# A change to a kernel

A Trainium2 kernel in Tile. Each change is traced through the code before it is run; then its result is given, and at the end why.

## The inputs

From the reference program:

~~~python
D_MODEL = 1024
BATCH = 1
SEQ = 256
DEPTH = 1
HEAD_DIM = 64
SB_HEADS = 8
SB_WIDTH = SB_HEADS * HEAD_DIM
RWKV_HEADS = 8
RWKV_WIDTH = RWKV_HEADS * HEAD_DIM
DECAY_RANK = 64
ICLR_RANK = 64
GATE_RANK = 128
RWKV_COLS = 3 * RWKV_WIDTH + DECAY_RANK + ICLR_RANK + GATE_RANK
IN_COLS = 3 * SB_WIDTH + RWKV_COLS + 2 * D_MODEL
PLE_DIM = 256
N_EXPERTS = 32
TOP_K = 4
EXPERT_HIDDEN = D_MODEL
SWIGLU_LIMIT = 7.0
SWIGLU_ALPHA = 1.702
Q_BLOCK = 128
MOE_BLOCK = 256
RMS_EPS = 1e-5
GN_EPS = 64e-5
kernel_name = "hybrid_stickbreak_rwkv7_moe_block"
_drawn_inputs = setup_inputs
def setup_inputs(seed: int = 0) -> dict:
    key = jax.random.key(seed)
    ks = jax.random.split(key, 32)
    L, D, E, F = DEPTH, D_MODEL, N_EXPERTS, EXPERT_HIDDEN
    nrm = lambda k, shape, s: jax.random.normal(k, shape, jnp.float32) * s
    return {
        "x": nrm(ks[0], (BATCH, SEQ, D), 1.0),
        "p": nrm(ks[1], (L, BATCH, SEQ, PLE_DIM), 1.0),
        "mix_norm_g": 1.0 + nrm(ks[2], (L, D), 0.02),
        "w_in": nrm(ks[3], (L, D, IN_COLS), D ** -0.5),
        "rwkv_mu": jax.random.uniform(ks[4], (L, RWKV_COLS), jnp.float32),
        "rwkv_w0": jax.random.uniform(ks[5], (L, RWKV_WIDTH), jnp.float32, -4.0, 1.0),
        "rwkv_w_up": nrm(ks[6], (L, DECAY_RANK, RWKV_WIDTH), 0.5 * DECAY_RANK ** -0.5),
        "rwkv_a0": nrm(ks[7], (L, RWKV_WIDTH), 0.1),
        "rwkv_a_up": nrm(ks[8], (L, ICLR_RANK, RWKV_WIDTH), ICLR_RANK ** -0.5),
        "rwkv_g_up": nrm(ks[9], (L, GATE_RANK, RWKV_WIDTH), GATE_RANK ** -0.5),
        "rwkv_k_k": 0.85 + nrm(ks[10], (L, RWKV_WIDTH), 0.05),
        "rwkv_k_a": 1.0 + nrm(ks[11], (L, RWKV_WIDTH), 0.05),
        "rwkv_r_k": nrm(ks[12], (L, RWKV_HEADS, HEAD_DIM), 0.1),
        "rwkv_lnx_w": 1.0 + nrm(ks[13], (L, RWKV_WIDTH), 0.02),
        "rwkv_lnx_b": nrm(ks[14], (L, RWKV_WIDTH), 0.01),
        "w_out_a": nrm(ks[15], (L, SB_WIDTH, D), SB_WIDTH ** -0.5),
        "w_out_b": nrm(ks[16], (L, RWKV_WIDTH, D), RWKV_WIDTH ** -0.5),
        "w_out": nrm(ks[17], (L, D, D), D ** -0.5),
        "ffn_norm_g": 1.0 + nrm(ks[18], (L, D), 0.02),
        "router_w": nrm(ks[19], (L, D, E), D ** -0.5),
        "router_b": nrm(ks[20], (L, E), 0.01),
        "exp_w1": nrm(ks[21], (L, E, D, 2 * F), D ** -0.5),
        "exp_b1": nrm(ks[22], (L, E, 2 * F), 0.01),
        "exp_w2": nrm(ks[23], (L, E, F, D), F ** -0.5),
        "exp_b2": nrm(ks[24], (L, E, D), 0.01),
        "ple_norm_g": 1.0 + nrm(ks[25], (L, D), 0.02),
        "ple_gate_w": nrm(ks[26], (L, D, D), D ** -0.5),
        "ple_proj_w": nrm(ks[27], (L, PLE_DIM, D), PLE_DIM ** -0.5),
        "final_norm_g": 1.0 + nrm(ks[28], (D,), 0.02),
    }
def setup_inputs(seed=0):
    import zlib
    import numpy as np
    out = dict(_drawn_inputs(seed))
    spreads = {}
    factors = {'rwkv_lnx_w': 2.733,
     'rwkv_lnx_b': 8.764,
     'exp_b1': 8.0,
     'exp_b2': 8.0,
     'ple_norm_g': 47.72,
     'final_norm_g': 7.513}
    for name, (base, spread) in spreads.items():
        noise = np.random.default_rng([zlib.crc32(name.encode()), seed]).standard_normal(out[name].shape)
        drawn = base * np.exp(spread * noise) if base else spread * noise
        out[name] = __import__('jax').numpy.asarray(drawn.astype(out[name].dtype))
    for name, factor in factors.items():
        out[name] = (out[name] * factor).astype(out[name].dtype)
    return out
~~~

## The kernel

This version passes the check below. Parts that the changes do not touch are left out, as marked.

~~~python
import math
from contextlib import ExitStack
import concourse.bass as bass
import concourse.tile as tile
from concourse import mybir
from concourse.bass import ds
from concourse._compat import with_exitstack
F32 = mybir.dt.float32
F32R = mybir.dt.float32r
I32 = mybir.dt.int32
U32 = mybir.dt.uint32
AF = mybir.ActivationFunctionType
OP = mybir.AluOpType
AX = mybir.AxisListType
PSUM = bass.MemoryType.PSUM
P = 128
D = 1024
KT = 8
S = 256
TB = 2
NE = 32
TOPK = 4
CAP = 64
SBW = 512
GN_EPS = 64e-5
# ... lines 26 to 32 stand in the diff
    tc: tile.TileContext,
    x, p, mix_norm_g, w_in, rwkv_mu, rwkv_w0, rwkv_w_up, rwkv_a0, rwkv_a_up,
    rwkv_g_up, rwkv_k_k, rwkv_k_a, rwkv_r_k, rwkv_lnx_w, rwkv_lnx_b,
    w_out_a, w_out_b, w_out, ffn_norm_g, router_w, router_b,
    exp_w1, exp_b1, exp_w2, exp_b2, ple_norm_g, ple_gate_w, ple_proj_w,
    final_norm_g, out,
    dbg=None, stop=99,
):
    nc = tc.nc
    V, A, G, PE = nc.vector, nc.scalar, nc.gpsimd, nc.tensor
    if dbg is None:
        dbg = lambda name, ap_: None
# ... lines 45 to 48 left out
    cst = ctx.enter_context(tc.tile_pool(name="cst", bufs=1))
    stream = ctx.enter_context(tc.tile_pool(name="stream", bufs=2))
    small = ctx.enter_context(tc.tile_pool(name="small", bufs=2))
    def mm(o, l, r, start, stop):
        PE.matmul(o, l, r, start=start, stop=stop)
    pro = ExitStack()
    gpool = pro.enter_context(tc.tile_pool(name="gpool", bufs=1, side="right"))
    apB = pro.enter_context(tc.tile_pool(name="apB", bufs=1, side="right"))
    apool_cm = ExitStack()
    ap_ = apool_cm.enter_context(tc.tile_pool(name="apool", bufs=1))
    x_sb = ap_.tile([P, TB, D], F32, tag="AR", name="x_sb")
    xv = x.rearrange("(tb q) d -> q tb d", q=P)
    for tb in range(TB):
# ... lines 62 to 65 left out
    def put_rows(key, ap, n):
        COL[key] = row[0]
        (A if key == "mix" else G).dma_start(prow[row[0]:row[0] + n, :], ap.rearrange("(n q) -> n q", q=P))
# ... lines 69 to 72 left out
    put_rows("a0", rwkv_a0[0], 4)
    put_rows("kk", rwkv_k_k[0], 4)
    put_rows("ka", rwkv_k_a[0], 4)
    put_rows("rk", rwkv_r_k[0].rearrange("h n -> (h n)"), 4)
    put_rows("lw", rwkv_lnx_w[0], 4)
    put_rows("lb", rwkv_lnx_b[0], 4)
    put_rows("ple", ple_norm_g[0], 8)
    put_rows("ffn", ffn_norm_g[0], 8)
    NROW = row[0]
    assert NROW == 66
    def load_piece(src, shape, pool=None):
# ... lines 84 to 92 stand in the diff
                wl.rearrange("q (a b) -> q a b", b=shape[1]))
    w_in_v = w_in.rearrange("(kt q) c -> q kt c", q=P)
    d0 = ap_.tile([P, P], F32, tag="d0", name="d0")
    G.iota(d0, pattern=[[1, P]], base=0, channel_multiplier=-1,
           allow_small_or_imprecise_dtypes=True)
    ident = cst.tile([P, P], F32, name="ident")
    V.tensor_scalar(ident, d0, 0.0, None, op0=OP.is_equal)
    ones = cst.tile([P, P], F32, name="ones")
    V.memset(ones, 1.0)
    triu = cst.tile([P, P], F32, name="triu")
    V.tensor_scalar(triu, d0, 0.0, None, op0=OP.is_gt)
    iota64 = cst.tile([P, 2, CAP], F32, name="iota64")
    G.iota(iota64, pattern=[[0, 2], [1, CAP]], base=1, channel_multiplier=0,
           allow_small_or_imprecise_dtypes=True)
    iota32 = cst.tile([P, NE], F32, name="iota32")
    G.iota(iota32, pattern=[[1, NE]], base=0, channel_multiplier=0,
           allow_small_or_imprecise_dtypes=True)
    i2 = cst.tile([P, CAP], F32, name="i2")
    V.tensor_tensor(i2, ident[:, 0:64], ident[:, 64:128], op=OP.add)
# ... lines 112 to 114 left out
    V.tensor_copy(identr, ident)
    tri_ge = ap_.tile([P, P], F32, tag="tri_ge", name="tri_ge")
    V.tensor_scalar(tri_ge, d0, 0.0, None, op0=OP.is_le)
# ... lines 118 to 124 left out
    V.tensor_tensor(rowi, rowi, coli, op=OP.bitwise_xor)
# ... lines 126 to 128 left out
    V.tensor_scalar(blk, xg, 64.0, None, op0=OP.is_lt)
    ltm = ap_.tile([P, P], F32, tag="e6", name="ltm")
    V.tensor_scalar(ltm, d0, 0.0, None, op0=OP.is_lt)
    V.tensor_tensor(xg, xg, ltm, op=OP.mult)
# ... lines 133 to 135 left out
    for l in range(6):
        V.tensor_tensor(lvl[:, l, :], lvl[:, l, :], lvl[:, l + 1, :], op=OP.subtract)
    V.tensor_tensor(lvl, lvl, ident.unsqueeze(1).to_broadcast([P, 7, P]), op=OP.add)
# ... lines 139 to 142 left out
    V.tensor_scalar(hge, hsel, 0.0, None, op0=OP.is_ge)
    V.scalar_tensor_tensor(hsel, hsel, 64.0, hge, op0=OP.is_lt, op1=OP.mult)
    pps_cm = ExitStack()
    pps = pps_cm.enter_context(tc.tile_pool(name="pps", bufs=2, space=PSUM))
    def bank(tag, bufs):
        return pps.tile([P, 512], F32, tag=tag, name=tag, bufs=bufs)
    def rstd_of(ss, n, scale, eps, tag):
        ms = small.tile([P, n], F32, tag=tag + "m", name=tag + "m")
        V.tensor_scalar(ms, ss, scale, eps, op0=OP.mult, op1=OP.add)
        r = small.tile([P, n], F32, tag=tag + "r", name=tag + "r")
        G.tensor_tensor(r, ms, nhalf[:, 0:n], op=OP.pow)
        return r
    def norm_T(src, junk, gcols, hH, hL, tag):
        ss = small.tile([P, TB], F32, tag="nss", name="nss")
        for tb in range(TB):
            A.activation(junk[tb], src[:, tb, :], AF.Square, accum_out=ss[:, tb:tb + 1])
        rs = rstd_of(ss, TB, 1.0 / D, RMS_EPS, "n")
        for tb in range(TB):
            if tb == 0:
                V.tensor_scalar(junk[tb], src[:, tb, :], rs[:, tb:tb + 1], None, op0=OP.mult)
            else:
                A.activation(junk[tb], src[:, tb, :], AF.Copy, scale=rs[:, tb:tb + 1])
        for k2 in range(4):
            ps = bank(tag, 2)
            for i in range(2):
                for tb in range(TB):
                    kt = 2 * k2 + i
                    PE.transpose(ps[:, i * 256 + tb * 128:i * 256 + (tb + 1) * 128],
                                 junk[tb][:, kt * P:(kt + 1) * P], ident)
            for i in range(2):
                kt = 2 * k2 + i
                pv = ps[:, i * 256:(i + 1) * 256]
                A.activation(hH[:, kt, :], pv, AF.Copy, scale=gcols[:, kt:kt + 1])
                V.scalar_tensor_tensor(hL[:, kt, :], pv, gcols[:, kt:kt + 1], hH[:, kt, :].bitcast(F32),
                                       op0=OP.mult, op1=OP.subtract)
    pc = cst.tile([P, NROW], F32, name="pc")
    psp = bank("z", 2)
    PE.transpose(psp[:, 0:NROW], prow, ident[0:NROW, 0:NROW])
    V.tensor_copy(pc, psp[:, 0:NROW])
    def col(key, i=0, n=1):
        return pc[:, COL[key] + i:COL[key] + i + n]
    omu = ap_.tile([P, 14], F32, tag="omu", name="omu")
    V.tensor_scalar(omu, col("mu", 0, 14), -1.0, 1.0, op0=OP.mult, op1=OP.add)
    oka = ap_.tile([P, 4], F32, tag="oka", name="oka")
    V.tensor_scalar(oka, col("ka", 0, 4), -1.0, 1.0, op0=OP.mult, op1=OP.add)
    def z_T(w, ps):
        wh, wl = w
        for i in range(2):
            o = ps[:, i * 256:(i + 1) * 256]
            cs = slice(i * P, (i + 1) * P)
            for kt in range(KT):
                mm(o, wh[:, kt, cs], hTH[:, kt, :], kt == 0, False)
                mm(o, wh[:, kt, cs], hTL[:, kt, :], False, False)
                mm(o, wl[:, kt, cs], hTH[:, kt, :], False, kt == KT - 1)
                if kt % 4 == 3:
                    yield 0
    def z_tok(w, ps, lH, lL):
        wh, wl = w
        for tb in range(TB):
            o = ps[:, tb * 256:(tb + 1) * 256]
            ts_ = slice(tb * P, (tb + 1) * P)
            for kt in range(KT):
                mm(o, lH[:, kt, ts_], wh[:, kt, :], kt == 0, False)
                mm(o, lL[:, kt, ts_], wh[:, kt, :], False, False)
                mm(o, lH[:, kt, ts_], wl[:, kt, :], False, kt == KT - 1)
                if kt % 4 == 3:
                    yield 0
    def run(gen):
        for _ in gen:
            pass
    def e4(tag):
        return ap_.tile([P, 4, S], F32, tag=tag, name="t_" + tag)
    def flat(t):
        return t.rearrange("q a b -> q (a b)")
    def lerp(ps, dst, m):
        for i in range(2):
            mu = col("mu", m + i)
            pv = ps[:, i * 256:(i + 1) * 256]
            A.activation(dst[:, i, :], pv, AF.Copy, scale=omu[:, m + i:m + i + 1])
            V.scalar_tensor_tensor(dst[:, i, 1:S], pv[:, 0:S - 1], mu, dst[:, i, 1:S],
                                   op0=OP.mult, op1=OP.add)
# ... lines 224 to 230 left out
    def load_next():
        if pos[0] < len(plan):
# ... lines 233 to 240 left out
            st_q.append((load_piece(src, sh), sh))
    def split_next():
        if pos[1] < len(plan):
            pos[1] += 1
            st, sh = st_q.pop(0)
# ... lines 246 to 252 left out
    for _ in range(2):
# ... lines 254 to 266 left out
    ps = bank("z", 2)
# ... lines 268 to 274 left out
        ps = bank("z", 2)
# ... lines 276 to 278 left out
    sg = e4("e4")
    a_t = e4("e5")
    g_t = e4("e6")
    for which in range(3):
        for c in range(2):
            ps = bank("r", 2)
            for i in range(2):
                j = 2 * c + i
                o = ps[:, i * 256:(i + 1) * 256]
                cs = slice(j * P, (j + 1) * P)
# ... lines 289 to 315 left out
    V.tensor_tensor(sg, Lm, sg, op=OP.subtract)
# ... lines 317 to 319 left out
    A.activation(Dk, Lm, AF.Exp, scale=-CDEC)
    Di = e4("e10")
    A.activation(Di, Lm, AF.Exp, scale=CDEC)
    sv = small.tile([P, 4], F32, tag="sv", name="sv")
    A.activation(sv, svx, AF.Exp, scale=-CDEC)
    Dp = e4("e7")
    A.activation(Dp, sg, AF.Exp, scale=-CDEC)
    dbg("@kk", None)
    pss = bank("r", 2)
    for tb in range(TB):
# ... lines 330 to 338 left out
        for tb in range(TB):
# ... lines 340 to 348 left out
        ps = bank("z", 2)
# ... lines 350 to 369 left out
    V.tensor_tensor(kp, kp, k_t, op=OP.mult)
    AR = ap_.tile([P, 4, 2, S], F32, tag="AR", name="AR")
    V.scalar_tensor_tensor(AR[:, :, 0, :], kkn, -1.0, Dp, op0=OP.mult, op1=OP.mult)
    V.tensor_tensor(a_t, kkn, a_t, op=OP.mult)
    V.tensor_tensor(AR[:, :, 1, :], r_t, Dk, op=OP.mult)
    V.tensor_tensor(a_t, a_t, Di, op=OP.mult)
    Bt = a_t
    Kt = Di
    V.tensor_tensor(Kt, kp, Di, op=OP.mult)
# ... lines 379 to 387 left out
    def rwkv_chain():
        gram = {}
        MT, T, TT, X = {}, {}, {}, {}
        for tb in range(TB):
            dbg(f"@gram{tb}", None)
            MT[tb] = ap_.tile([P, 8, P], F32R, tag=("e7", "e14")[tb], name="MT")
            for h in range(8):
                j, pp = divmod(h, 2)
                rows = slice(pp * 64, pp * 64 + 64)
                cs = slice(tb * P, (tb + 1) * P)
# ... lines 398 to 410 left out
        for tb in range(TB):
# ... lines 412 to 440 left out
        for tb in range(TB):
# ... lines 442 to 484 left out
        for tb in range(TB):
# ... lines 486 to 552 left out
        pss = bank("t", 4)
        for tb in range(TB):
# ... lines 555 to 561 left out
        V.tensor_tensor(yc, yc, g_t, op=OP.mult)
# ... lines 563 to 580 left out
        ps = bank("z", 2)
# ... lines 582 to 588 left out
    def att_pair(j, qc, kc, vc):
# ... lines 590 to 592 left out
        t = ap_.tile([P, 2, 384], F32, tag="at", name="at", bufs=1)
        for pp in range(2):
            rows = slice(pp * 64, pp * 64 + 64)
# ... lines 596 to 600 left out
        A.activation(t, t, AF.Exp, scale=-1.0)
        A.activation(t, t, AF.Ln, bias=1.0)
        V.scalar_tensor_tensor(t, z, 0.0, t, op0=OP.max, op1=OP.add)
# ... lines 604 to 621 left out
        ps = bank("r", 2)
# ... lines 623 to 654 left out
    def outproj(key, yH, yL):
        for c in range(2):
            dbg("@oproj", None)
            wh, wl = next_w()
            for c2 in range(2):
                ps = bank("z", 2)
                for i in range(2):
                    o = ps[:, i * 256:(i + 1) * 256]
                    cs = slice((2 * c2 + i) * P, (2 * c2 + i + 1) * P)
                    for j in range(4):
                        mm(o, wh[:, j, cs], yH[:, j, :], j == 0, False)
                        mm(o, wh[:, j, cs], yL[:, j, :], False, False)
                        mm(o, wl[:, j, cs], yH[:, j, :], False, j == 3)
                    yield 0
                gt = gates[key, 2 * c + c2]
                V.tensor_tensor(flat(gt), flat(gt), ps, op=OP.mult)
    def fill_gen():
        box = []
        for n in qkv(0, box):
            yield n
# ... lines 675 to 677 left out
        for n in mix(chain(att_pair(0, *box), att_pair(1, *box)), rest):
            yield n
        for n in rest:
            yield n
        for n in qkv(1, qkv1):
            yield n
        rest = chain(gate_chunk(("b", 0)), gate_chunk(("b", 1)), gate_chunk(("b", 2)), gate_chunk(("b", 3)))
        for n in mix(chain(att_pair(2, *qkv1), att_pair(3, *qkv1)), rest):
            yield n
        for n in rest:
            yield n
        for n in outproj("a", yaH, yaL):
            yield n
    fill = fill_gen()
    for n in rwkv_chain():
        for _ in range(n):
            next(fill, None)
# ... lines 695 to 697 left out
    apool_cm.close()
    ex = ctx.enter_context(tc.tile_pool(name="ex", bufs=1, reuse_waits="tile"))
    acc = ex.tile([P, TB, D], F32, name="acc")
    for tb in range(TB):
        nc.sync.dma_start(acc[:, tb, :], xv[:, tb, :])
    gB = ex.tile([P, D], F32, tag="y", name="gB", bufs=3)
    nc.sync.dma_start(gB, ffn_norm_g[0:1, :].partition_broadcast(P))
    rb = ex.tile([P, NE], F32, name="rb")
    nc.sync.dma_start(rb, router_b[0:1, :].partition_broadcast(P))
    rw = ex.tile([P, KT, NE], F32, name="rw")
    nc.sync.dma_start(rw, router_w[0].rearrange("(kt q) e -> q kt e", q=P))
    V.tensor_tensor(rw, rw, col("ffn", 0, 8).unsqueeze(2).to_broadcast([P, KT, NE]), op=OP.mult)
    mH, mL = [], []
    for c in range(4):
        ga, gb = gates["a", c], gates["b", c]
        V.tensor_tensor(ga, ga, gb, op=OP.add)
        mH.append(gpool.tile([P, 2, S], F32R, tag=f"gm1_{2 * c}", name=f"mH{c}"))
        mL.append(gpool.tile([P, 2, S], F32R, tag=f"gm1_{2 * c + 1}", name=f"mL{c}"))
        A.activation(mH[c], ga, AF.Copy)
        V.tensor_tensor(mL[c], ga, mH[c].bitcast(F32), op=OP.subtract)
    dbg("@wout", None)
    xT = ex.tile([P, KT, S], F32, tag="gu", name="xT")
    xg = [ex.tile([P, D], F32, tag="y", name="xg", bufs=3) for _ in range(TB)]
    ss4 = small.tile([P, TB, 4], F32, tag="ss4", name="ss4")
    lgp = bank("r", 2)
    def after(c):
        pst = bank("t", 4)
        for i in range(2):
            for tb in range(TB):
                PE.transpose(pst[:, i * 256 + tb * P:i * 256 + (tb + 1) * P],
                             acc[:, tb, (2 * c + i) * P:(2 * c + i + 1) * P], ident)
        A.activation(flat(xT[:, 2 * c:2 * c + 2, :]), pst, AF.Copy)
    for c in range(4):
        ps = bank("z", 2)
        cs = slice(c * 256, (c + 1) * 256)
        wh, wl = next_w()
        for tb in range(TB):
            o = ps[:, tb * 256:(tb + 1) * 256]
            ts_ = slice(tb * P, (tb + 1) * P)
            for kt in range(KT):
                lH, lL = mH[kt // 2][:, kt % 2, ts_], mL[kt // 2][:, kt % 2, ts_]
                mm(o, lH, wh[:, kt, :], kt == 0, False)
                mm(o, lL, wh[:, kt, :], False, False)
                mm(o, lH, wl[:, kt, :], False, kt == KT - 1)
        V.tensor_tensor(acc[:, :, cs], acc[:, :, cs], ps.rearrange("q (a b) -> q a b", b=256), op=OP.add)
        for tb in range(TB):
            sqj = ex.tile([P, 256], F32, tag="sqj", name="sqj")
            A.activation(sqj, acc[:, tb, cs], AF.Square, accum_out=ss4[:, tb, c:c + 1])
            G.tensor_tensor(xg[tb][:, cs], acc[:, tb, cs], gB[:, cs], op=OP.mult)
# ... lines 747 to 749 left out
    dbg("x1", acc)
    dbg("@route", None)
    ss = small.tile([P, TB], F32, tag="nss", name="ss2")
    V.tensor_reduce(ss, ss4, axis=AX.X, op=OP.add)
    rs = rstd_of(ss, TB, 1.0 / D, RMS_EPS, "n")
    for tb in range(TB):
        for kt in range(KT):
            mm(lgp[:, tb * NE:(tb + 1) * NE], xT[:, kt, tb * P:(tb + 1) * P], rw[:, kt, :], kt == 0, kt == KT - 1)
    lg = ex.tile([P, TB, NE], F32, name="lg")
    mx = ex.tile([P, TB, 8], F32, name="mx")
    ix = ex.tile([P, TB, 8], U32, name="ix")
    for tb in range(TB):
        V.scalar_tensor_tensor(lg[:, tb, :], lgp[:, tb * NE:(tb + 1) * NE], rs[:, tb:tb + 1], rb,
                               op0=OP.mult, op1=OP.add)
# ... lines 764 to 767 left out
    V.tensor_tensor(gt, mx[:, :, 0:TOPK], mx[:, :, 0:1].to_broadcast([P, TB, TOPK]), op=OP.subtract)
# ... lines 769 to 771 left out
    oh = ex.tile([P, TB * TOPK, NE], F32, name="oh")
    V.tensor_tensor(oh, iota32.unsqueeze(1).to_broadcast([P, TB * TOPK, NE]),
                    ixf.rearrange("q b k -> q (b k)").unsqueeze(2).to_broadcast([P, TB * TOPK, NE]),
                    op=OP.is_equal)
    mask = ex.tile([P, TB, NE], F32, name="mask")
    V.tensor_reduce(mask, oh.rearrange("q (b k) e -> q b e k", k=TOPK), axis=AX.X, op=OP.add)
    rkp = bank("r", 2)
    mm(rkp[:, 0:NE], triu, mask[:, 0, :], True, True)
    mm(rkp[:, NE:2 * NE], triu, mask[:, 1, :], True, False)
    mm(rkp[:, NE:2 * NE], ones, mask[:, 0, :], False, True)
    mm(rkp[:, 2 * NE:3 * NE], ones, mask[:, 0, :], True, False)
    mm(rkp[:, 2 * NE:3 * NE], ones, mask[:, 1, :], False, True)
    slot = ex.tile([P, TB, NE], F32, name="slot")
    V.scalar_tensor_tensor(slot, rkp[:, 0:2 * NE].rearrange("q (b e) -> q b e", e=NE), 1.0, mask,
                           op0=OP.add, op1=OP.mult)
    gsum = small.tile([P, TB], F32, tag="gsum", name="gsum")
    V.tensor_reduce(gsum, gt, axis=AX.X, op=OP.add)
    V.reciprocal(gsum, gsum)
    V.tensor_tensor(gt, gt, gsum.unsqueeze(2).to_broadcast([P, TB, TOPK]), op=OP.mult)
    V.tensor_tensor(oh, oh, gt.rearrange("q b k -> q (b k)").unsqueeze(2).to_broadcast([P, TB * TOPK, NE]),
                    op=OP.mult)
    Wg = ex.tile([P, TB, NE], F32, name="Wg")
    V.tensor_reduce(Wg, oh.rearrange("q (b k) e -> q b e k", k=TOPK), axis=AX.X, op=OP.add)
    dbg("Wg", Wg)
    cnt = small.tile([P, 1], F32, tag="cnt", name="cnt")
    V.tensor_reduce(cnt, rkp[:, 2 * NE:3 * NE], axis=AX.X, op=OP.max)
    cnti = small.tile([P, 1], I32, tag="cnti", name="cnti")
    V.tensor_copy(cnti, cnt)
    over = nc.values_load(cnti[0:1, 0:1], min_val=0, max_val=S)
    wov_g = ex.tile([P, TB, NE], F32, name="wov_g")
    V.scalar_tensor_tensor(wov_g, slot, float(CAP), Wg, op0=OP.is_gt, op1=OP.mult)
    hfH = ex.tile([P, TB, D], F32R, tag="hfH", name="hfH")
    hfL = ex.tile([P, TB, D], F32R, tag="hfL", name="hfL")
    for tb in range(TB):
        A.activation(hfH[:, tb, :], xg[tb], AF.Copy, scale=rs[:, tb:tb + 1])
        V.scalar_tensor_tensor(hfL[:, tb, :], xg[tb], rs[:, tb:tb + 1], hfH[:, tb, :].bitcast(F32),
                               op0=OP.mult, op1=OP.subtract)
    dbg("hf", hfH)
    pps_cm.close()
    pro.close()
    if stop <= 2:
        return
    dbg("@setup", None)
    st2 = ctx.enter_context(tc.tile_pool(name="st2", bufs=1, side="right", reuse_waits="tile"))
# ... lines 816 to 843 stand in the diff
            ptr[0] += 1
            k, e, n, hh = seq[i]
            src = {"w1": w1v[e], "w2": w2v[e], "pg": gwv}[k][:, hh * 4:hh * 4 + 4, n * 512:(n + 1) * 512]
            if i % NST < 2:
                ldq.append(load_piece(src, (4, 512)))
            else:
                st = st2.tile([P, 2048], F32, tag="st2", name="st2", bufs=NST - 2)
                nc.sync.dma_start(st.rearrange("q (a b) -> q a b", b=512), src)
                ldq.append(st)
    def issue_splits(upto):
# ... lines 854 to 906 stand in the diff
            gt_t[e] = (xbank("gT"), xbank("uT"))
        for i in range(2):
            for f in (2 * n, 2 * n + 1):
                mm(gt_t[e][i][:, f * 64:(f + 1) * 64], gu_t[e][:, i, f * P:(f + 1) * P], i2, True, True)
    def swiglu(e):
# ... lines 912 to 951 stand in the diff
    ps = xbank("m", 2)
    for tb in range(TB):
        PE.transpose(ps[0:NE, tb * P:(tb + 1) * P], Wg[:, tb, :], ident)
    V.tensor_copy(wgT, ps[0:NE, 0:S])
    for tb in range(TB):
        for n in range(2):
            cs = slice(n * 512, (n + 1) * 512)
            ps = xbank("sc")
            mm(ps, wgT[:, tb * P:(tb + 1) * P], b2s[:, cs], True, True)
# ... lines 961 to 976 stand in the diff
                cs = slice(n * 512, (n + 1) * 512)
                bb = ex.tile([P, 512], F32, tag="us", name="bb")
# ... lines 979 to 990 stand in the diff
                    V.tensor_tensor(gu, pss[tb], bb, op=OP.add)
                    g2 = gu.rearrange("q (f two) -> q two f", two=2)
                    gs = ex.tile([P, 512], F32, tag="gs", name="ogs")
                    V.tensor_scalar(gs[:, 0:256], g2[:, 0, :], 7.0, None, op0=OP.min)
                    A.activation(gs[:, 256:512], gs[:, 0:256], AF.Sigmoid, scale=1.702)
                    V.tensor_tensor(gs[:, 0:256], gs[:, 0:256], gs[:, 256:512], op=OP.mult)
                    V.tensor_scalar(gs[:, 256:512], g2[:, 1, :], 7.0, -7.0, op0=OP.min, op1=OP.max)
                    V.scalar_tensor_tensor(gs[:, 0:256], gs[:, 256:512], 1.0, gs[:, 0:256],
                                           op0=OP.add, op1=OP.mult)
                    ps = xbank("m", 2)
                    for f in range(2):
                        PE.transpose(ps[:, f * P:(f + 1) * P], gs[:, f * P:(f + 1) * P], ident)
                    V.tensor_copy(hT[n // 2][:, 2 * (n % 2):2 * (n % 2) + 2, tb * P:(tb + 1) * P],
                                  ps[:, 0:256].rearrange("q (a b) -> q a b", b=P))
            for n in range(2):
# ... lines 1006 to 1012 stand in the diff
                        for k in range(2):
                            mm(pss[tb], hT[qq // 2][:, 2 * (qq % 2) + k, tb * P:(tb + 1) * P], st[:, k, :],
                               qq == 0 and k == 0, qq == 3 and k == 1)
# ... lines 1016 to 1046 stand in the diff
    nc.sync.dma_start(psb_, p.rearrange("(tb q) c -> q tb c", q=P))
    pw = ex.tile([P, 2, D], F32, tag="hfL", name="pw")
    nc.sync.dma_start(pw, ple_proj_w[0].rearrange("(kt q) d -> q kt d", q=P))
    pT = ex.tile([P, 2, S], F32, tag="sg", name="pT")
    ps = xbank("m", 2)
    for kt in range(2):
        for tb in range(TB):
            PE.transpose(ps[:, kt * 256 + tb * P:kt * 256 + (tb + 1) * P],
                         psb_[:, tb, kt * P:(kt + 1) * P], ident)
    V.tensor_copy(flat(pT), ps)
    pp_ = ex.tile([P, TB, D], F32, tag="hfH", name="pp_")
    for tb in range(TB):
        for n in range(2):
            ps = xbank("m", 2)
            for kt in range(2):
                mm(ps, pT[:, kt, tb * P:(tb + 1) * P], pw[:, kt, n * 512:(n + 1) * 512], kt == 0, kt == 1)
            A.activation(pp_[:, tb, n * 512:(n + 1) * 512], ps, AF.Copy)
    fB = ex.tile([P, D], F32, tag="y", name="fB", bufs=3)
    nc.sync.dma_start(fB, final_norm_g.unsqueeze(0).partition_broadcast(P))
    dbg("@plen", None)
    hn = [ex.tile([P, D], F32, tag="y", name="hn", bufs=3) for _ in range(TB)]
    hpH = [ex.tile([P, 4, S], F32R, tag="xp", name="hpH", bufs=2) for _ in range(2)]
    hpL = [ex.tile([P, 4, S], F32R, tag="hp", name="hpL", bufs=2) for _ in range(2)]
    ss = small.tile([P, TB], F32, tag="nss", name="ss3")
    for tb in range(TB):
        A.activation(hn[tb], acc[:, tb, :], AF.Square, accum_out=ss[:, tb:tb + 1])
    rs = rstd_of(ss, TB, 1.0 / D, RMS_EPS, "n")
    V.tensor_scalar(hn[0], acc[:, 0, :], rs[:, 0:1], None, op0=OP.mult)
    A.activation(hn[1], acc[:, 1, :], AF.Copy, scale=rs[:, 1:2])
    gcols = col("ple", 0, 8)
    for k2 in range(4):
        ps = xbank("gu", 2)
        for i in range(2):
            for tb in range(TB):
                kt = 2 * k2 + i
                PE.transpose(ps[:, i * 256 + tb * P:i * 256 + (tb + 1) * P],
                             hn[tb][:, kt * P:(kt + 1) * P], ident)
        for i in range(2):
            kt = 2 * k2 + i
            pv = ps[:, i * 256:(i + 1) * 256]
            A.activation(hpH[kt // 4][:, kt % 4, :], pv, AF.Copy, scale=gcols[:, kt:kt + 1])
            V.scalar_tensor_tensor(hpL[kt // 4][:, kt % 4, :], pv, gcols[:, kt:kt + 1],
                                   hpH[kt // 4][:, kt % 4, :].bitcast(F32), op0=OP.mult, op1=OP.subtract)
    dbg("@pleg", None)
    ss4 = small.tile([P, TB, 2], F32, tag="ss4", name="ss5")
    for n in range(2):
# ... lines 1093 to 1099 stand in the diff
                    mm(pss[tb], hpH[hh][:, k, ts_], wh[:, k, :], hh == 0 and k == 0, False)
                    mm(pss[tb], hpL[hh][:, k, ts_], wh[:, k, :], False, False)
                    mm(pss[tb], hpH[hh][:, k, ts_], wl[:, k, :], False, hh == 1 and k == 3)
        for tb in range(TB):
            sg_ = ex.tile([P, 512], F32, tag=("gs", "sg")[tb], name="psg")
            A.activation(sg_, pss[tb], AF.Sigmoid)
            V.tensor_tensor(sg_, sg_, pp_[:, tb, cs], op=OP.mult)
            V.tensor_tensor(acc[:, tb, cs], acc[:, tb, cs], sg_, op=OP.add)
            us = ex.tile([P, 512], F32, tag="us", name="psq")
            A.activation(us, acc[:, tb, cs], AF.Square, accum_out=ss4[:, tb, n:n + 1])
    dbg("@fin", None)
    ss = small.tile([P, TB], F32, tag="nss", name="ss6")
    V.tensor_reduce(ss, ss4, axis=AX.X, op=OP.add)
    rs = rstd_of(ss, TB, 1.0 / D, RMS_EPS, "n")
    ov = out.rearrange("(tb q) d -> q tb d", q=P)
    for tb in range(TB):
        for n in range(2):
            cs = slice(n * 512, (n + 1) * 512)
            V.scalar_tensor_tensor(acc[:, tb, cs], acc[:, tb, cs], rs[:, tb:tb + 1], fB[:, cs],
                                   op0=OP.mult, op1=OP.mult)
            (nc.sync if n == 0 else A).dma_start(ov[:, tb, cs], acc[:, tb, cs])
_INS = ["x", "p", "mix_norm_g", "w_in", "rwkv_mu", "rwkv_w0", "rwkv_w_up", "rwkv_a0", "rwkv_a_up",
        "rwkv_g_up", "rwkv_k_k", "rwkv_k_a", "rwkv_r_k", "rwkv_lnx_w", "rwkv_lnx_b",
        "w_out_a", "w_out_b", "w_out", "ffn_norm_g", "router_w", "router_b",
        "exp_w1", "exp_b1", "exp_w2", "exp_b2", "ple_norm_g", "ple_gate_w", "ple_proj_w",
        "final_norm_g"]
_OUTS = [((1, 256, 1024), "float32")]
def kernel(**inputs):
# ... lines 1128 to 1134 left out
    for name in _INS:
        a = _np.ascontiguousarray(inputs[name])
        arrays[f"in_{name}_dram"] = a
        args.append(nc.dram_tensor(f"in_{name}_dram", a.shape, _mybir.dt.from_np(a.dtype),
                                   kind="ExternalInput").ap())
    for i, (shape, dtype) in enumerate(_OUTS):
        dt = _mybir.dt.from_np(_np.dtype(dtype))
        args.append(nc.dram_tensor(f"out_{i}_dram", shape, dt, kind="ExternalOutput").ap())
# ... lines 1143 to 1146 left out
~~~

## The check

Each version is built for the chip and then run in the instruction-level simulator with its race detector on. The run must end, and the outputs must be finite and agree with the reference within bounds. A version can fail by a data race, a semaphore race, a deadlock, NaN or inf, wrong values, a read of memory that it has not written, or a refusal by the build. The simulator fills memory that was never written with NaN and refuses most reads of bytes that still belong to an earlier tile. Tile gives a tile its slot at its first write; tiles of one tag take their slots in the order in which the code first writes them, while other ready work may be reordered; a deadlock over slots is found when the kernel is built.

## Change 1, to the kernel above

~~~diff
--- before.py
+++ after.py
@@ -26,7 +26,8 @@
 RMS_EPS = 1e-5
 CDEC = math.exp(-0.5)
 NREF = 1
-OVF_AT = 3
+OVF_AT = 4
+SWL = 3
 @with_exitstack
 def tile_decoder_block(
     ctx: ExitStack,
@@ -84,9 +85,9 @@
         st = (pool or stream).tile([P, 2048], F32, tag="st", name="st", bufs=2)
         nc.sync.dma_start(st.rearrange("q (a b) -> q a b", b=shape[1]), src)
         return st
-    def split_piece(st, shape):
-        wh = stream.tile([P, 2048], F32R, tag="wh", name="wh", bufs=2)
-        wl = stream.tile([P, 2048], F32R, tag="wl", name="wl", bufs=2)
+    def split_piece(st, shape, pool=None):
+        wh = (pool or stream).tile([P, 2048], F32R, tag="wh", name="wh", bufs=1 if pool else 2)
+        wl = (pool or stream).tile([P, 2048], F32R, tag="wl", name="wl", bufs=1 if pool else 2)
         A.activation(wh, st, AF.Copy)
         V.tensor_tensor(wl, st, wh.bitcast(F32), op=OP.subtract)
         return (wh.rearrange("q (a b) -> q a b", b=shape[1]),
@@ -816,28 +817,29 @@
     xps = ctx.enter_context(tc.tile_pool(name="xps", bufs=1, space=PSUM, reuse_waits="tile"))
     def xbank(tag, bufs=1):
         return xps.tile([P, 512], F32, tag=tag, name=tag, bufs=bufs)
-    b1f = ex.tile([64, 2 * D], F32, tag="gu", name="b1f")
-    for i in range(2):
-        nc.sync.dma_start(b1f[32 * i:32 * i + 32, :], exp_b1[0])
-    b1s = ex.tile([64, 2 * D], F32R, name="b1s")
+    b1f = ex.tile([P, D], F32, tag="gu", name="b1f")
+    for i in range(4):
+        nc.sync.dma_start(b1f[32 * i:32 * i + 32, :], exp_b1[0][:, (i // 2) * D:(i // 2 + 1) * D])
+    b1s = ex.tile([P, D], F32R, name="b1s")
     A.activation(b1s, b1f, AF.Copy)
-    V.tensor_tensor(b1s[32:64, :], b1f[32:64, :], b1s[32:64, :].bitcast(F32), op=OP.subtract)
-    ohb = ex.tile([64, NE], F32R, name="ohb")
-    V.tensor_scalar(ohb, i2[0:64, 0:NE], 0.5, None, op0=OP.mult)
-    V.tensor_scalar(ohb[32:64, :], i2[32:64, 32:64], 0.5, None, op0=OP.mult)
+    for i in (32, 96):
+        V.tensor_tensor(b1s[i:i + 32, :], b1f[i:i + 32, :], b1s[i:i + 32, :].bitcast(F32), op=OP.subtract)
+    ohb = ex.tile([P, NE], F32R, name="ohb")
+    for i in range(4):
+        V.tensor_scalar(ohb[32 * i:32 * i + 32, :], i2[32 * i:32 * i + 32, 32 * (i % 2):32 * (i % 2) + 32], 0.5,
+                        None, op0=OP.mult)
     w1v = exp_w1[0].rearrange("e (kt q) f -> e q kt f", q=P)
     w2v = exp_w2[0].rearrange("e (kt q) f -> e q kt f", q=P)
     gwv = ple_gate_w[0].rearrange("(kt q) c -> q kt c", q=P)
     seq = []
     for e in range(NE + 1):
-        for n in range(4):
-            if e < NE:
-                seq += [("w1", e, n, 0), ("w1", e, n, 1)]
-            if e > 0 and n < 2:
-                seq += [("w2", e - 1, n, 0), ("w2", e - 1, n, 1)]
+        w1p = [("w1", e, n, hh) for n in range(4) for hh in range(2)] if e < NE else []
+        w2p = [("w2", e - 1, n, hh) for n in range(2) for hh in range(2)] if e > 0 else []
+        seq += w1p[:6] + w2p[:2] + w1p[6:] + w2p[2:] if e < NE - 1 else w1p + w2p
     seq += [("pg", 0, n, h) for n in range(2) for h in range(2)]
     ldq, spq, ptr = [], {}, [0, 0]
     NST = 8
+    NW = 3
     def issue_loads(upto):
         while ptr[0] < min(upto, len(seq)):
             i = ptr[0]
@@ -854,53 +856,59 @@
         while ptr[1] < min(upto, len(seq)):
             i = ptr[1]
             ptr[1] += 1
-            spq[seq[i]] = split_piece(ldq.pop(0), (4, 512))
+            spq[seq[i]] = split_piece(ldq.pop(0), (4, 512), st2 if i % 3 == 2 else None)
             issue_loads(i + 1 + NST)
-    def piece(key):
-        i = seq.index(key)
-        issue_splits(i + 2)
-        return spq.pop(key)
     issue_loads(NST)
-    xp_t, pt_t, gu_t, gt_t, hp_t, y_t = {}, {}, {}, {}, {}, {}
-    def prep(e):
+    p_t, xp_t, xs_t, pp_t, pt_t, gu_t, gt_t, hp_t, y_t, ps_t = ({} for _ in range(10))
+    i64 = iota64.rearrange("q a b -> q (a b)")
+    def onehots(e):
         dbg("@prep", None)
         p1 = ex.tile([P, TB, CAP], F32R, tag="p1", name="p1", bufs=2)
         p2 = ex.tile([P, TB, P], F32, tag="p2", name="p2", bufs=2)
-        i64 = iota64.rearrange("q a b -> q (a b)")
         for tb in range(TB):
             G.tensor_scalar(p1[:, tb, :], iota64[:, 0, :], slot[:, tb, e:e + 1], None, op0=OP.is_equal)
+        for tb in range(TB):
             G.tensor_scalar(p2[:, tb, :], i64, slot[:, tb, e:e + 1], Wg[:, tb, e:e + 1],
                             op0=OP.is_equal, op1=OP.mult)
-        xp = ex.tile([P, KT, P], F32R, tag="xp", name="xp", bufs=2)
-        for k2 in range(2):
-            ps = xbank("m", 2)
-            for k in range(4):
-                kt = 4 * k2 + k
-                for i, hf in enumerate((hfH, hfL)):
-                    for tb in range(TB):
-                        mm(ps[:, k * P + i * 64:k * P + i * 64 + 64], hf[:, tb, kt * P:(kt + 1) * P],
-                           p1[:, tb, :], tb == 0, tb == 1)
-            A.activation(flat(xp[:, 4 * k2:4 * k2 + 4, :]), ps, AF.Copy)
-        xp_t[e] = xp
-        ps = xbank("m", 2)
-        for tb in range(TB):
-            PE.transpose(ps[:, tb * P:(tb + 1) * P], p2[:, tb, :], ident)
-        pt = ex.tile([P, S], F32, tag="pt", name="pt", bufs=3)
-        A.activation(pt, ps[:, 0:S], AF.Copy)
-        pt_t[e] = pt
-    def m1(e, n):
+        p_t[e] = (p1, p2)
+    def gather(e, kt):
+        dbg("@prep", None)
+        if kt == 0:
+            xp_t[e] = ex.tile([P, KT, P], F32R, tag="xp", name="xp", bufs=2)
+        if kt % 4 == 0:
+            xs_t[e] = xbank("m", 2)
+        ps = xs_t[e]
+        for i, hf in enumerate((hfH, hfL)):
+            for tb in range(TB):
+                mm(ps[:, (kt % 4) * P + i * 64:(kt % 4) * P + i * 64 + 64], hf[:, tb, kt * P:(kt + 1) * P],
+                   p_t[e][0][:, tb, :], tb == 0, tb == 1)
+    def gather_out(e, k2):
+        A.activation(flat(xp_t[e][:, 4 * k2:4 * k2 + 4, :]), xs_t[e], AF.Copy)
+    def scat_T(e):
+        dbg("@prep", None)
+        ps = pp_t[e] = xbank("m", 2)
+        for tb in range(TB):
+            PE.transpose(ps[:, tb * P:(tb + 1) * P], p_t[e][1][:, tb, :], ident)
+    def scat_out(e):
+        pt_t[e] = ex.tile([P, S], F32, tag="pt", name="pt", bufs=4)
+        A.activation(pt_t[e], pp_t[e][:, 0:S], AF.Copy)
+    def m1(e, n, hh, wh, wl):
         dbg("@m1", None)
+        if hh == 0:
+            ps = ps_t["gu", e, n] = xbank("gu", 2)
+            rows = slice(64 * (n // 2), 64 * (n // 2) + 64)
+            mm(ps, ohb[rows, e:e + 1].to_broadcast([64, P]), b1s[rows, (n % 2) * 512:(n % 2 + 1) * 512],
+               True, False)
+        ps = ps_t["gu", e, n]
+        for k in range(4):
+            kt = 4 * hh + k
+            mm(ps, xp_t[e][:, kt, :], wh[:, k, :], False, False)
+            mm(ps, xp_t[e][:, kt, :], wl[:, k, :], False, kt == 7)
+    def m1_out(e, n):
         if n == 0:
             gu_t[e] = ex.tile([P, 2, D], F32, tag="gu", name="gu")
-        ps = xbank("gu", 2)
-        mm(ps, ohb[:, e:e + 1].to_broadcast([64, P]), b1s[:, n * 512:(n + 1) * 512], True, False)
-        for hh in range(2):
-            wh, wl = piece(("w1", e, n, hh))
-            for k in range(4):
-                kt = 4 * hh + k
-                mm(ps, xp_t[e][:, kt, :], wh[:, k, :], False, False)
-                mm(ps, xp_t[e][:, kt, :], wl[:, k, :], False, kt == 7)
-        A.activation(gu_t[e][:, :, n * 256:(n + 1) * 256], ps.rearrange("q (f two) -> q two f", two=2), AF.Copy)
+        A.activation(gu_t[e][:, :, n * 256:(n + 1) * 256],
+                     ps_t.pop(("gu", e, n)).rearrange("q (f two) -> q two f", two=2), AF.Copy)
     def tr(e, n):
         dbg("@tr", None)
         if n == 0:
@@ -912,40 +920,55 @@
         dbg("@sw", None)
         gp, up = gt_t.pop(e)
         gs = ex.tile([P, 512], F32, tag="gs", name="gs")
+        us = ex.tile([P, 512], F32, tag="us", name="us")
+        sg_ = ex.tile([P, 512], F32, tag="sg", name="sg_")
         V.tensor_scalar(gs, gp, 7.0, None, op0=OP.min)
-        sg_ = ex.tile([P, 512], F32, tag="sg", name="sg_")
+        V.tensor_scalar(us, up, 7.0, -7.0, op0=OP.min, op1=OP.max)
+        yield
         A.activation(sg_, gs, AF.Sigmoid, scale=1.702)
-        us = ex.tile([P, 512], F32, tag="us", name="us")
-        V.tensor_scalar(us, up, 7.0, -7.0, op0=OP.min, op1=OP.max)
         G.tensor_tensor(gs, gs, sg_, op=OP.mult)
+        yield
         V.scalar_tensor_tensor(us, us, 1.0, gs, op0=OP.add, op1=OP.mult)
-        hp = ex.tile([P, KT, P], F32R, tag="hp", name="hp", bufs=2)
+        yield
+        hp = hp_t[e] = ex.tile([P, KT, P], F32R, tag="hp", name="hp", bufs=2)
         u3 = us.rearrange("q (a b) -> q a b", b=64)
         A.activation(hp[:, :, 0:64], u3, AF.Copy)
+        yield
         V.tensor_tensor(hp[:, :, 64:P], u3, hp[:, :, 0:64].bitcast(F32), op=OP.subtract)
-        hp_t[e] = hp
-    def m2(e, n):
+    def m2(e, n, hh, wh, wl):
         dbg("@m2", None)
+        if hh == 0:
+            ps_t["y"] = xbank("y", 1)
+        for k in range(4):
+            kt = 4 * hh + k
+            mm(ps_t["y"], hp_t[e][:, kt, :], wh[:, k, :], kt == 0, False)
+            mm(ps_t["y"], hp_t[e][:, kt, :], wl[:, k, :], False, kt == 7)
+    def m2_out(e, n):
         if n == 0:
             y_t[e] = ex.tile([P, D], F32, tag="y", name="y", bufs=3)
-        ps = xbank("y", 1)
-        for hh in range(2):
-            wh, wl = piece(("w2", e, n, hh))
-            for k in range(4):
-                kt = 4 * hh + k
-                mm(ps, hp_t[e][:, kt, :], wh[:, k, :], kt == 0, False)
-                mm(ps, hp_t[e][:, kt, :], wl[:, k, :], False, kt == 7)
-        A.activation(y_t[e][:, n * 512:(n + 1) * 512], ps, AF.Copy)
-    def scatter(e):
+        A.activation(y_t[e][:, n * 512:(n + 1) * 512], ps_t["y"], AF.Copy)
+    def scatter(e, u):
         dbg("@sc", None)
-        for tb in range(TB):
-            for n in range(2):
-                ps = xbank("sc")
-                cs = slice(n * 512, (n + 1) * 512)
-                for i, ee in enumerate((e - 1, e)):
-                    mm(ps, pt_t[ee][:, tb * P:(tb + 1) * P], y_t[ee][:, cs], i == 0, i == 1)
-                V.tensor_tensor(acc[:, tb, cs], acc[:, tb, cs], ps, op=OP.add)
-    prep(0)
+        n, tb = divmod(u, 2)
+        ps = ps_t["sc"] = xbank("sc")
+        cs = slice(n * 512, (n + 1) * 512)
+        for i, ee in enumerate((e - 1, e)):
+            mm(ps, pt_t[ee][:, tb * P:(tb + 1) * P], y_t[ee][:, cs], i == 0, i == 1)
+    def scatter_out(e, u):
+        n, tb = divmod(u, 2)
+        cs = slice(n * 512, (n + 1) * 512)
+        V.tensor_tensor(acc[:, tb, cs], acc[:, tb, cs], ps_t["sc"], op=OP.add)
+    def nexts(g):
+        return lambda: next(g, None)
+    ms = ExitStack()
+    ms.enter_context(tc.manual_schedule())
+    onehots(0)
+    for kt in range(8):
+        gather(0, kt)
+        if kt % 4 == 3:
+            gather_out(0, kt // 4)
+    scat_T(0)
+    scat_out(0)
     b2s = ex.tile([NE, D], F32, tag="y", name="b2s", bufs=3)
     nc.sync.dma_start(b2s, exp_b2[0])
     wgT = ex.tile([NE, S], F32, name="wgT")
@@ -961,16 +984,16 @@
             V.tensor_tensor(acc[:, tb, cs], acc[:, tb, cs], ps, op=OP.add)
     def overflow():
         dbg("@ovf", None)
-        hf = [ex.tile([P, D], F32, tag="y", name="hf", bufs=3) for _ in range(TB)]
-        hfT = ex.tile([P, KT, S], F32, tag="gu", name="hfT")
-        for tb in range(TB):
-            V.tensor_tensor(hf[tb], hfH[:, tb, :].bitcast(F32), hfL[:, tb, :].bitcast(F32), op=OP.add)
+        hfT = [ex.tile([P, 4, S], F32, tag="hp", name="hfT", bufs=2) for _ in range(2)]
+        for tb in range(TB):
+            hf = ex.tile([P, D], F32, tag="y", name="hf", bufs=3)
+            V.tensor_tensor(hf, hfH[:, tb, :].bitcast(F32), hfL[:, tb, :].bitcast(F32), op=OP.add)
             for kt in range(KT):
-                ps = xbank("m", 2)
-                PE.transpose(ps[:, 0:P], hf[tb][:, kt * P:(kt + 1) * P], ident)
-                V.tensor_copy(hfT[:, kt, tb * P:(tb + 1) * P], ps[:, 0:P])
+                ps = xbank("gu", 2)
+                PE.transpose(ps[:, 0:P], hf[:, kt * P:(kt + 1) * P], ident)
+                V.tensor_copy(hfT[kt // 4][:, kt % 4, tb * P:(tb + 1) * P], ps[:, 0:P])
         with tc.For_i(0, NE, 1) as ei:
-            hT = [ex.tile([P, 4, S], F32, tag=t, name="hT", bufs=2) for t in ("hp", "xp")]
+            hT = [ex.tile([P, 4, S], F32, tag=t, name="hT", bufs=n) for t, n in (("y", 3), ("xp", 2))]
             wcol = small.tile([P, TB], F32, tag="wcol", name="wcol", bufs=1)
             V.tensor_copy(wcol, wov_g[:, :, ds(ei, 1)].rearrange("q b o -> q (b o)"))
             for n in range(4):
@@ -979,12 +1002,12 @@
                 nc.sync.dma_start(bb, exp_b1[0, ds(ei, 1), cs].partition_broadcast(P))
                 pss = [xbank("gu", 2) for _ in range(TB)]
                 for qq in range(4):
-                    st = ex.tile([P, 2, 512], F32, tag="y", name="ow", bufs=3)
+                    st = ex.tile([P, 2, 512], F32, tag="gu", name="ow")
                     nc.sync.dma_start(st, exp_w1[0, ds(ei, 1), qq * 256:(qq + 1) * 256, cs].rearrange(
                         "o (kt q) f -> q (o kt) f", q=P))
                     for tb in range(TB):
                         for k in range(2):
-                            mm(pss[tb], hfT[:, 2 * qq + k, tb * P:(tb + 1) * P], st[:, k, :],
+                            mm(pss[tb], hfT[qq // 2][:, 2 * (qq % 2) + k, tb * P:(tb + 1) * P], st[:, k, :],
                                qq == 0 and k == 0, qq == 3 and k == 1)
                 for tb in range(TB):
                     gu = ex.tile([P, 512], F32, tag="sg", name="ogu")
@@ -1006,7 +1029,7 @@
                 cs = slice(n * 512, (n + 1) * 512)
                 pss = [xbank("gu", 2) for _ in range(TB)]
                 for qq in range(4):
-                    st = ex.tile([P, 2, 512], F32, tag="y", name="ow2", bufs=3)
+                    st = ex.tile([P, 2, 512], F32, tag="gu", name="ow2")
                     nc.sync.dma_start(st, exp_w2[0, ds(ei, 1), qq * 256:(qq + 1) * 256, cs].rearrange(
                         "o (kt q) f -> q (o kt) f", q=P))
                     for tb in range(TB):
@@ -1016,31 +1039,56 @@
                 for tb in range(TB):
                     V.scalar_tensor_tensor(acc[:, tb, cs], pss[tb], wcol[:, tb:tb + 1], acc[:, tb, cs],
                                            op0=OP.mult, op1=OP.add)
-    for e in range(NE + 1):
-        if e == OVF_AT:
+    first = {}
+    for i, (k, e, n, hh) in enumerate(seq):
+        first.setdefault((k, e), i)
+        first[k, e, n, hh] = i
+    pre, post = {}, {}
+    def due(d, i, fn, *a):
+        d.setdefault(i, []).append((fn, a))
+    NP = first["pg", 0]
+    for e in range(NE):
+        b = first["w1", e]
+        if e + 1 < NE:
+            due(pre, b, onehots, e + 1)
+            for kt in range(8):
+                due(post, b + kt, gather, e + 1, kt)
+            due(pre, b + 4, gather_out, e + 1, 0)
+            due(pre, b + 8, gather_out, e + 1, 1)
+            c = b + 7 if e == 0 else b + 9
+            due(post, c, scat_T, e + 1)
+            due(pre, c + 1, scat_out, e + 1)
+        for n in range(4):
+            c = first["w1", e, n, 1]
+            due(pre, c + 1, m1_out, e, n)
+            due(post, c + 1, tr, e, n)
+        g = swiglu(e)
+        c = first["w1", e, 3, 1]
+        for i in range(5):
+            due(post, c + (SWL + i if e + 1 < NE else 1 + i // 2), nexts(g))
+        for n in range(2):
+            due(pre, first["w2", e, n, 1] + 1, m2_out, e, n)
+        if e % 2 == 1:
+            c = first["w2", e, 1, 1] + 1
+            for u in range(4):
+                i = c + 2 * u if e < NE - 1 else c + u
+                due(post, i, scatter, e, u)
+                due(pre, i + 1, scatter_out, e, u)
+    issue_splits(NW - 1)
+    for i in range(NP + 6):
+        if i == first.get(("w1", OVF_AT)):
             with tc.If(over > CAP):
                 overflow()
-        if e < NE:
-            m1(e, 0)
-        if e > 0:
-            m2(e - 1, 0)
-        if e < NE:
-            m1(e, 1)
-            tr(e, 0)
-        if e > 0:
-            m2(e - 1, 1)
-        if e < NE:
-            m1(e, 2)
-            tr(e, 1)
-        if e > 0 and e % 2 == 0:
-            scatter(e - 1)
-        if e < NE:
-            m1(e, 3)
-            tr(e, 2)
-            if e + 1 < NE:
-                prep(e + 1)
-            tr(e, 3)
-            swiglu(e)
+        for fn, a in pre.pop(i, []):
+            fn(*a)
+        if i < NP:
+            issue_splits(i + NW)
+            k, e, n, hh = seq[i]
+            (m1 if k == "w1" else m2)(e, n, hh, *spq.pop(seq[i]))
+        for fn, a in post.pop(i, []):
+            fn(*a)
+    assert not pre and not post
+    ms.close()
     dbg("x2", acc)
     dbg("@ple", None)
     psb_ = ex.tile([P, TB, 256], F32, tag="gs", name="psb_")
@@ -1093,7 +1141,8 @@
         pss = [xbank(t) for t in ("gT", "uT")]
         cs = slice(n * 512, (n + 1) * 512)
         for hh in range(2):
-            wh, wl = piece(("pg", 0, n, hh))
+            issue_splits(NP + 2 * n + hh + NW)
+            wh, wl = spq.pop(("pg", 0, n, hh))
             for tb in range(TB):
                 ts_ = slice(tb * P, (tb + 1) * P)
                 for k in range(4):
~~~

### Trace

**Step 1, the hunks in order.**
- Constants: `OVF_AT` 3 to 4, new `SWL = 3`.
- `split_piece` takes a pool; tags `wh`/`wl` gain one slot each in `st2`.
- `b1f`/`b1s` become [128, 1024], `ohb` [128, 32]. `seq` is reordered, `NW = 3`.
- `issue_splits` sends pieces with `i % 3 == 2` to `st2`. `piece` is gone.
- `prep` is split into `onehots`, `gather`, `gather_out`, `scat_T`, `scat_out` (banks `m`, tags `p1`, `p2`, `xp`, `pt` with 4 slots).
- `m1`, `m2` and `scatter` are split into a matmul part and an evacuation part.
- `swiglu` becomes a generator with four yields.
- The code now runs under `tc.manual_schedule()`.
- Overflow: `hfT` moves to tag `hp`, `hT` to `y` and `xp`, `ow`/`ow2` to `gu`, the transposes of `hf` to bank `gu`.
- The main loop is driven by `pre`, `seq`, `post`; the PLE pieces call `issue_splits` directly.

**Step 2, bias.** Does the folded bias keep its values? `b1f` rows 0-31 and 32-63 hold columns 0-1023, and rows 64-95 and 96-127 hold columns 1024-2047. Starts 32 and 96 are turned into the low parts. `i2[p, j]` is 1 where p mod 64 = j, so rows 64-95 with columns 0:32 and rows 96-127 with columns 32:64 are identities times 0.5. For n = 3, `rows` is 64:128 and the columns are 512:1024, hence bias columns 1536-2047. Both operands start at partition 64, which makes them one row tile. Correct.

**Step 3, space.** `st2` grows from 48 to 64 KiB. `ex` is roughly 83 KiB: `acc` 8, `y` 12, `gu` 8, `hfH`/`hfL` 16, `b1s` 4, `xp` 8, `hp` 8, `pt` 4, `gs`/`sg`/`us` 6, the rest small. `stream` is 48 and the constants about 5. The total is near 200 KiB; the Trainium skill's SBUF page puts the usable size at about 208 KiB. PSUM tags m2, gu2, y, sc, gT, uT make 8 banks. Both fit.

**Step 4, weight ring.** `issue_splits(NW - 1)` makes pieces 0 and 1, and trip i makes piece i+2. Stream slots take 0, 1, 3, 4, 6, 7, and `st2` takes 2, 5, 8. Piece 3 is written at trip 1 into piece 0's slot, after trip 0 emitted its matmuls. Piece 5 is written at trip 3 into piece 2's slot, after trip 2. Load i+8 follows split i into the same slot (8 slots, 2 + 6). No slot waits on a later instruction.

**Step 5, indices.** Expert 0 gives 8 pieces at 0..7. Row e = 1..30 gives 12 pieces from b = 8 + 12(e-1): w1 n0-n2 at b..b+5, w2(e-1, n0) at b+6, b+7, w1 n3 at b+8, b+9, w2(e-1, n1) at b+10, b+11. Row 31 starts at 368 with w1 in 368..375 and w2(30) in 376..379. w2(31) is 380..383, so `NP` = 384.

**Step 6, gathers.** `gather(e+1, kt)` runs after trips b..b+7 and the outs come before b+4 and b+8. For e = 0 `scat_T(1)` follows `gather(1, 7)` at post 7 and takes the `m` slot released at pre 4. `p1` and `p2` of expert 2 are written at pre 8, over expert 0's, whose readers came in the prologue. Each producer precedes its reader.

**Step 7, swiglu against tr.** Could `tr(1, 0)` at post 10 take gT/uT before expert 0's values are read? `m1_out(1, 0)` is at pre 10 and `tr(1, 0)` at post 10, while swiglu(0)'s first step is also at post 10. The list is filled for e = 0 first, so the reads of `gp` and `up` are emitted first. This suspicion does not hold.

**Step 8, swiglu against m2, a middle row.** Step k of swiglu(e) is at `post[c + SWL + k]` with c = b+9: posts b+12..b+16. `m2(e, 0)` is at (b+12)+6 = b+18. The fifth step, `V.tensor_tensor(hp[:, :, 64:P], ...)`, comes two trips earlier. Good for e = 1..30, with row 31's w2(30) at 376 checked against e = 30: b = 356, posts 368..372.

**Step 9, the first row.** For e = 0, c = `first["w1", 0, 3, 1]` = 7, so the five steps fall at posts 10, 11, 12, 13, 14. The yields split the body thus: 10 the clamps, 11 sigmoid and the product, 12 the `us` combination, 13 the copy `A.activation(hp[:, :, 0:64], ...)`, 14 the subtract into `hp[:, :, 64:P]`. Where is `m2(0, 0)`? In row 1, b = 8, so w2(0, 0, 0) is `seq[14]`. Trip 14 runs `(m1 if k == "w1" else m2)(...)` before `for fn, a in post.pop(i, [])`. The matmuls `mm(ps_t["y"], hp_t[e][:, kt, :], wh[:, k, :], ...)` for kt = 0..3 therefore read all 128 columns of each `hp` slice while columns 64..127 have no writer in program order.

**Step 10, can anything close that?** The tracked dependency goes by order of emission: these reads depend only on the earlier 0:64 write, and the subtract becomes a later writer that waits for the reads. `hp` of expert 0 is the first tile of tag `hp` written in `ex`; the overflow's `hfT` comes only at trip 44. The bytes at 64:P are thus unwritten or left from the closed `apool`. No line clears them. There is no cycle, so no deadlock precedes it.

**Step 11, last row.** For e = 31 the steps fall at posts 376, 376, 377, 377, 378, after `tr(31, 3)`; w2(31) is at 380. In order.

**Step 12, scatter and y.** scatter(1) is at posts 32, 34, 36, 38. y(2) is first written at pre 40, and three slots suffice. `scatter_out` precedes the next use of bank `sc`. `pt` with 4 slots covers a pair plus two ahead.

**Step 13, overflow at trip 44.** Live then are, among others, y(2), xp(4) and gT/uT of expert 3. Tags `hp`, `gu`, one `xp` and two `y` are free, so its tiles can be placed. The builder's treatment of `tc.If` under the manual schedule is not shown.

**Step 14, PLE.** The trips stop splitting at 386, so pieces 384 and 385 are ready. The next call asks for 387 and makes 386, by the same ring. No fault.

**Step 15, weighing.** The only fault found is certain on every schedule: trip 14 reads expert 0's low half of `hp` before post 14 writes it. It should show as a read of unwritten or stale bytes. The forecast is a failure by that read.

Verdict before the run: it reads memory that it has not written, or goes out of bounds (chance of passing: 4 in 100).

### Result

The version deadlocked.

~~~text
DeadlockException: Deadlock detected!
Tile pw_12180 (needed by I-12181, InstDMACopy from kernel.py::1097) is waiting for a slot of tag 'hfL' of pool 'ex' (bufs=1); all of that tag's slots are held by hfL_3105.
Tile hf_4228 (needed by I-4225, BassTileConditionalBlock from kernel.py::1080) is waiting for a slot of tag 'y' of pool 'ex' (bufs=3); only 1 of that tag's slots is held (by y_4153), but this control-flow block can't start until as many are free as its body uses.
If the tiles on a line above must be live at the same time, raise bufs= for their tag or give some of them another tag.
  line 1192, in kernel: with _tile.TileContext(nc) as tc:
~~~

## Trying a fix

The message holds the conditional block of `overflow()` back for tag `y`: one of 3 slots is held by y_4153, and the block needs as many free as its body uses. The body makes three `y` tiles: two of `hf`, now allocated per `tb`, and `hT[0]`, which the change moved to `y`. `OVF_AT = 4` puts it at trip 44, where y(2), written from trip 40, awaits scatter(3) at post 56. `pw_12180` waits on hfL_3105, whose later readers are stuck behind the block. The body must use two `y` slots: one `hf` for both halves suffices, whereas moving the block meets hp(2) at trip 40 or two live y at 56. Independently, step 9's read at trip 14 precedes its write at post 14; expert 0's swiglu must move one trip earlier.

~~~diff
--- before.py
+++ after.py
@@ -986,6 +986,6 @@
         dbg("@ovf", None)
         hfT = [ex.tile([P, 4, S], F32, tag="hp", name="hfT", bufs=2) for _ in range(2)]
-        for tb in range(TB):
-            hf = ex.tile([P, D], F32, tag="y", name="hf", bufs=3)
+        hf = ex.tile([P, D], F32, tag="y", name="hf", bufs=3)
+        for tb in range(TB):
             V.tensor_tensor(hf, hfH[:, tb, :].bitcast(F32), hfL[:, tb, :].bitcast(F32), op=OP.add)
             for kt in range(KT):
@@ -1066,5 +1066,5 @@
         c = first["w1", e, 3, 1]
         for i in range(5):
-            due(post, c + (SWL + i if e + 1 < NE else 1 + i // 2), nexts(g))
+            due(post, c + (SWL - (e == 0) + i if e + 1 < NE else 1 + i // 2), nexts(g))
         for n in range(2):
             due(pre, first["w2", e, n, 1] + 1, m2_out, e, n)
~~~

The block now needs two `y` slots, and two are free beside y(2). Tags `hp`, `gu` and one `xp` are free at trip 44, as are both `m` and both `gu` banks. Refilling `hf` waits for the first half's transposes. Expert 0's swiglu runs at posts 9 to 13: after `tr(0, 3)` at 8, before `tr(1, 0)` at 10 and the matmuls at 14. The remaining risk is how the builder counts the block's slots. Chance of passing: 77 in 100.

The patched version passed the check.

The run bears out the slot count: two `y` tiles fit beside y(2), and the block starts. The patch cures both places for the check; it was not run on a chip. The `SWL` hunk was not tested alone. Both uses of "must" before the run are too strong: the message also offers more `bufs=` or another tag for `y`, and ordering `m2(0, 0)` later would also serve.

## Why change 1 failed

The deciding rule is the message's: a conditional block starts only when each tag has as many free slots as its body uses for tiles that do not hold one yet, so a tile that is released only by code after the block can hold it for good. In the first kernel `hf` and `ow` also stood in `y`, but the block came before row 3, after `scatter(1)` and before `m2(2, 0)`, so no `y` tile was live.

The second fault's rule: a dependency follows program order, so a read emitted before the write of its bytes does not wait for that write.

On a chip. The build stops while the instructions are being ordered, so no program exists and nothing reaches a chip.

The trace in hindsight. Step 13 went wrong. It counted two free `y` slots and concluded that the block's "tiles can be placed" without counting what the body takes from `y`, and it did not ask who frees y(2). Step 10's "no deadlock precedes it" looked only at `hp`.

The fault of steps 9 and 10 holds on recount, but no run showed it by itself: the build stopped first, and the patched version moves the five parts of `swiglu(0)` to posts 9 to 13. Forecasting it as the result was wrong, because a deadlock over slots is found when the kernel is built.

To carry over. When a conditional block is moved, when tiles in its body change tag, or when a new order changes which tiles are live around it, count for each tag the slots its body uses for tiles that do not hold one yet, never more than the tag's `bufs`, against the slots free at that place. Where too few are free, check that whatever releases the held ones is not emitted after the block. A build-time slot deadlock ranks ahead of any fault that only a run can show.
